# A change to a kernel

A Trainium2 kernel in raw Bass. Each change is traced through the code before it is run; then its result is given, and at the end why.

## The inputs

From the reference program:

~~~python
D_MODEL = 1024
BATCH = 1
SEQ = 256
DEPTH = 1
NSA_HEADS = 8
NSA_KV_GROUPS = 2
NSA_HPG = NSA_HEADS // NSA_KV_GROUPS
NSA_HEAD_DIM = 64
CMP_BLOCK = 32
CMP_STRIDE = 16
CMP_HIDDEN = 256
SLC_BLOCK = 64
SLC_COUNT = 16
WINDOW = 512
Q_BLOCK = 128
ROPE_THETA = 500000.0
ROPE_DIM = NSA_HEAD_DIM // 4
RET_HEADS = 4
RET_HEAD_DIM = 128
RET_CHUNK = 128
RET_ROT_BASE = 10000.0
MLP_HIDDEN = 4 * D_MODEL
NORM_EPS = 1e-6
NEG = -1e30
BIG = 1e30
NSA_Q_W = NSA_HEADS * NSA_HEAD_DIM
NSA_KV_W = NSA_KV_GROUPS * NSA_HEAD_DIM
RET_W = RET_HEADS * RET_HEAD_DIM
IN_SIZES = (NSA_Q_W, NSA_KV_W, NSA_KV_W, NSA_KV_W, NSA_KV_W, NSA_KV_W, NSA_KV_W, 3 * NSA_HEADS,
            RET_W, RET_W, RET_W, RET_W, D_MODEL, D_MODEL)
IN_WIDTH = sum(IN_SIZES)
MEM_LEN = 256
EPS = 1e-6
CHUNK = 64
SSD_D_INNER = D_MODEL
SSD_HEAD_DIM = 64
SSD_HEADS = SSD_D_INNER // SSD_HEAD_DIM
SSD_GROUPS = 2
SSD_STATE = 128
SSD_CONV = 4
SSD_CONV_CH = SSD_D_INNER + 2 * SSD_GROUPS * SSD_STATE
DT_MIN = 1e-3
def setup_inputs(seed=0):
    out = dict(first_inputs(seed))
    for name, value in second_inputs(seed + 1).items():
        if name != "x":
            out[name + "_2"] = value
    return out
def setup_inputs(seed=0):
    import zlib
    import numpy as np
    out = dict(_drawn_inputs(seed))
    spreads = {}
    factors = {'norm_mix': 2.808,
     'cmp_pos_k': 8.0,
     'cmp_pos_v': 2.811,
     'norm_mix_2': 2.838,
     'ssd_conv_b_2': 4.543,
     'ssd_norm_2': 5.445,
     'gla_b_a_2': 8.0,
     'gla_norm_2': 8.0,
     'norm_xattn_2': 8.0,
     'norm_mem_2': 8.0,
     'norm_ffn_2': 12.1,
     'norm_final_2': 8.011,
     'ssd_D_2': 8.0}
    for name, (base, spread) in spreads.items():
        noise = np.random.default_rng([zlib.crc32(name.encode()), seed]).standard_normal(out[name].shape)
        drawn = base * np.exp(spread * noise) if base else spread * noise
        out[name] = __import__('jax').numpy.asarray(drawn.astype(out[name].dtype))
    for name, factor in factors.items():
        out[name] = (out[name] * factor).astype(out[name].dtype)
    return out
~~~

## The kernel

This version passes the check below. Parts that the changes do not touch are left out, as marked.

~~~python
import math
from collections import deque, namedtuple
from contextlib import ExitStack
import numpy as np
import concourse.bass as bass
import concourse.mybir as mybir
F32 = mybir.dt.float32
F32R = mybir.dt.float32r
I32 = mybir.dt.int32
ALU = mybir.AluOpType
ACT = mybir.ActivationFunctionType
AX = mybir.AxisListType
P = 128
D = 1024
# ... lines 15 to 21 left out
CONSTS = dict(upper=128, after=128, causal=128, cmask=30, crow=2, inv=72, keep=256, strips=32, own=8, decay=1024)
# ... lines 23 to 26 left out
SEMS = (
    "x00", "x01", "x10", "x11", "gain", "ident", "consts", "decay", "cols", "rows", "pos", "w1k", "w1v", "w2k", "w2v", "wa2", "mem", "out",
    "pe", "hi", "lo",
    "act_step", "dve_step", "pool_step",
    "final_col", "gain2", "sumsq", "zsq", "rstd", "z", "zrstd", "mlp_rstd", "x_scale", "spread", "xT_hi", "xT", "y",
    "zeros", "red", "trig", "q_rot", "r_rot", "gsig", "again", "no_keys", "win_end", "windows", "pc_sub", "pc_exp", "pc", "nmax", "weighed",
    "ret_sq", "ret_rstd", "ret", "oT_hi", "retT_hi", "gates", "mix", "mix_hi", "mixT", "up", "up_hi", "upT",
    "qk_hi", "qk", "w_sums", "u_sums", "us_hi", "usT", "first_product", "joined",
    "pad", "conv_in", "conv", "silu", "gated", "Aexp", "dt", "soft_e", "soft_exp", "soft_sq", "soft", "a", "a_twice", "narrow", "sel", "cs_hi", "decays", "X", "Xd", "Xd_hi", "Xd_parts", "E",
    "y_sq", "y_sum", "y_rstd", "y_out", "yT_gain", "yT_hi", "yT", "la", "la_min", "la_ln", "bcum", "bexp", "qt", "kt",
    "klast", "khexp", "kh", "dec", "e2", "r", "o_sum", "o_rstd", "o_out", "oT2_hi", "oT2",
    "px_max", "px", "mk_hi", "mk_lo", "mv_hi", "qx_hi", "pxT_hi", "ox_hi", "last_row", "before", "last_sum", "out_act", "out_rows",
)
Group = namedtuple("Group", "bank at use")
class Tile:
    def __init__(self, i, srcs, k, n, raw, h, l):
        self.i, self.srcs, self.k, self.n = i, srcs, k, n
        self.raw, self.h, self.l = raw, h, l
        self.slot = self.load = self.before = None
        self.sums = self.nth_sums = None
        self.release = None
def offsets(sizes):
    at, out = 0, {}
    for name, n in sizes.items():
        out[name] = (at, n)
        at += n
    return out, at
def bc(v, axis, shape):
    return v.unsqueeze(axis).to_broadcast(shape)
def halves(v):
    return v.rearrange("p (s n) -> p s n", s=2)
def chunks(v, n):
    return v.rearrange("p (c n) -> p c n", c=n)
class Room:
    def __init__(self, tensor, at):
        self.tensor, self.at = tensor, at
    def take(self, n):
        self.at += n
        assert self.at <= ROOM, self.at
        return self.tensor[:, self.at - n:self.at]
def build(nc, a, out):
    with ExitStack() as ctx:
        def sbuf(name, shape, dt=F32):
            return ctx.enter_context(nc.sbuf_tensor(name, shape, dt))
# ... lines 71 to 85 stand in the diff
        taken = [ctx.enter_context(nc.semaphore(f"s_taken{b}")) for b in range(8)]
        block = ctx.enter_context(nc.Block())
        def table(tensor, sizes):
            at, _ = offsets(sizes)
            return lambda n: tensor[:, at[n][0]:at[n][0] + at[n][1]]
        const, col, row = table(consts, CONSTS), table(cols, COLS), table(rows, ROWS)
        early = offsets(CONSTS)[0]["decay"][0]
        upper, after = const("upper"), const("after")
        def f32(at, n):
            return room[:, at:at + n]
        def pair(at, c):
            return [room_r[:, at + i * 256 * c:at + (i + 1) * 256 * c].rearrange("p (c n) -> p c n", c=c)
                    for i in range(2)]
        nstat = 0
        def stat(n):
            nonlocal nstat
            nstat += n
            assert nstat <= 256
            return ssq[:, nstat - n:nstat]
        xT = pair(0, 8)
        norm_gain = {MIX: "norm_mix", MLP: "norm_mlp", MIX2: "norm_mix_2", MEM: "norm_mem_2",
                     XATTN: "norm_xattn_2", FFN: "norm_ffn_2"}
        sq_of = {MIX: 0, MLP: 1, MIX2: 2, MEM: 3, XATTN: 4, FFN: 5, "final": 6}
        sums = [[[stat(1) for _ in range(2)] for _ in range(2)] for _ in sq_of]
        rstd2 = [stat(2) for _ in sq_of]
        rstd = [[v[:, t:t + 1] for t in range(2)] for v in rstd2]
        zsums = [[stat(1) for _ in range(2)] for _ in range(2)]
        zsq, zboth, zrstd = ([stat(1) for _ in range(2)] for _ in range(3))
        mlp_rstd, x_scale, x_minus = stat(2), stat(2), stat(2)
        gain2 = final_col[:, 8:16]
        sum_D = stat(1)
        last_sums = [stat(1), stat(1), stat(1)]
        nth_rstd = {MIX: 0, MLP: 1, MEM: 2, XATTN: 3, FFN: 4, "final": 5}
        z = f32(24576, 2048).rearrange("p (t n) -> p t n", t=2)
        r1 = Room(room, 8192)
        tmp_all = r1.take(2048)
        tmp = [tmp_all[:, 512 * i:512 * i + 512] for i in range(4)]
        qkv = r1.take(2 * 1560).rearrange("p (t n) -> p t n", t=2)
        sin, cos = (r1.take(144).rearrange("p (t f) -> p t f", t=2) for _ in range(2))
        half_of = lambda g: slice(64 * g, 64 * g + 64)
        KC, VC, KS, VS, KW, VW, NG = 8, 11, 14, 17, 20, 22, 24
        heads = qkv[:, :, 0:64 * NG].rearrange("p t (h d) -> p t h d", d=64)
        rqk_all = r1.take(2048)
        ang, posf = rqk_all[:, 0:144].rearrange("p (t f) -> p t f", t=2), rqk_all[:, 144:146]
# ... lines 130 to 139 left out
        k_parts = [room_r[:, at_sig1 + i:at_sig1 + i + 512].rearrange("p (b n) -> p b n", b=2) for i in (3072, 3584)]
# ... lines 141 to 154 left out
        def probs_of(p):
            nk = P * (p // 4 + 1)
            return big[:, p % 2, 0:4 * nk].rearrange("p (g b n) -> p g b n", g=2, b=2)
# ... lines 158 to 172 left out
        r2 = Room(room, 8192)
# ... lines 174 to 183 left out
        cs, sel = room_r[:, 8448:8704], room_r[:, 8704:8720]
# ... lines 185 to 217 left out
        Xd_parts = [room_r[:, at_ke:at_ke + 1024], room_r[:, at_Xd:at_Xd + 1024]]
        CB_parts = [room_r[:, 8720:8976].rearrange("p (g n) -> p g n", g=2),
                    room_r[:, at_Xd + 1024:at_Xd + 1792].rearrange("p (g n) -> p g n", g=2)[:, :, P:256]]
        dec = r2.take(16)
        dec3 = dec.rearrange("p (h c) -> p h c", c=4)
        tmpg = chunks(big[:, 0, :], 4)
# ... lines 224 to 228 left out
        mv = [room_r[:, i:i + 2048].rearrange("p (t n) -> p t n", t=2) for i in (at_sig, 14336)]
        qx = chunks(room_r[:, at_sig + 2048:at_sig + 4096], 8)
        qx_rest = [chunks(room_r[:, i:i + 512], 2) for i in (at_a1, at_a1 + 512, at_sig + 4096, at_sig + 4608)]
        px = f32(12288, 2048).rearrange("p (t h n) -> p t h n", t=2, h=4)
        pxT = [room_r[:, i:i + 2048].rearrange("p (h m n) -> p h m n", h=4, m=2) for i in (0, 2048)]
# ... lines 234 to 243 left out
        def tensor(e):
            count, uses, fifo, seen = 0, [0] * 8, deque(range(8)), {}
            def need(sem, n):
                if seen.get(id(sem), 0) < n:
                    seen[id(sem)] = n
                    e.wait_ge(sem, n)
# ... lines 250 to 258 left out
            def neighbours():
                free = list(fifo)
                b = next(b for n in range(2, 9) for b in sorted(free[:n]) if b + 1 in free[:n])
                for own in (b, b + 1):
                    fifo.remove(own)
                    fifo.appendleft(own)
# ... lines 265 to 303 left out
            def fm(name, w, c0, cn, hT, ready, first=0, paired=False):
                K = w.shape[0] // P
                for q0 in range(256 * first, cn, 256):
                    nb = min(256, cn - q0)
                    own = [weight(w[k0 * P:(k0 + 4) * P, c0 + q0:c0 + q0 + nb], 4, nb, paired) for k0 in range(0, K, 4)]
                    b = bank()
                    for c in range(0, nb, P):
                        ps = psum[:, b, 2 * c:2 * c + 256]
                        for k0, t in zip(range(0, K, 4), own):
# ... lines 313 to 327 left out
                    own[-1].release = count
                    yield
            def tm(name, w, c0, cn, hT, ready, ahead=False, first=0):
                K = w.shape[0] // P
                depths = [2] * (K // 2)
                for b0 in range(512 * first, cn, 512):
                    nb = min(512, cn - b0)
                    own = [bank(), bank()]
# ... lines 336 to 338 left out
                    for deep, next_deep in zip(depths, depths[1:] + [0]):
# ... lines 340 to 342 left out
                        def product(t, of, part, begins=False, ends_=False):
                            for k in ks:
                                ready(k, t)
                                last = e.matmul(psum[:, own[t], 0:nb], hT[of][:, k, t * P:t * P + P], part[:, k - k0, :],
# ... lines 347 to 356 left out
                        else:
                            for t in range(2):
# ... lines 359 to 361 left out
                                ends(product(t, 0, w_.l, False, True), (name, b0 // 512, t), own[t])
# ... lines 363 to 368 left out
            def first_block(name, w):
                own, n = [bank(), bank()], 512
                def product(w_, k0, t, of, part, begins=False, ends_=False):
                    for k in range(k0, k0 + w_.k):
                        last = e.matmul(psum[:, own[t], :], xT[of][:, k, t * P:t * P + P], part[:, k - k0, :],
# ... lines 374 to 403 left out
                        product(w_, k0, t, 0, w_.h)
                    if k0 < 6:
                        need(s["lo"], w_.i + 1)
                        for t in range(2):
                            product(w_, k0, t, 0, w_.l)
                    for t in range(2):
                        if k0 == 4:
                            need(s["xT"], 3 + t)
                        last = product(w_, k0, t, 1, w_.h)
                    if k0 < 6:
                        w_.release = done(last)
                    yield
                need(s["lo"], w_.i + 1)
                for t in range(2):
                    ends(product(w_, 6, t, 0, w_.l, False, True), (name, 0, t), own[t])
                w_.release = count
                yield
            def narrow_in_strips():
                b = bank()
                need(s["narrow"], 32)
                out_of(*(("turn", MIX2, t, q) for t, q in BLOCKS))
                for k in range(8):
                    r = 32 * (k % 4)
                    last = e.matmul(psum[r:r + 32, b, 0:256], narrow[:, k, :], big[:, :, k * P:k * P + P],
                                    start=k < 4, stop=k >= 4)
                ends(last, "strips", b)
            def strips_added():
                out_of("strips")
                b = bank()
                for t in range(2):
                    last = group(psum[:, b, 16 * t:16 * t + 16],
                                 [(in_strips[:, t * P:t * P + P], const("strips")[:, 16:32])])
                ends(last, "dt", b)
                b = bank()
                for i in range(2):
                    last = group(psum[64 * i:64 * i + 16, b, 0:256], [(const("strips")[:, 0:16], in_strips)])
                ends(last, "a1", b)
            def step(n=1):
                for _ in range(n):
                    next(fill, None)
            def chain(*gens):
                for g in gens:
                    yield from g
            def run(*gens):
                for _ in chain(fill, *gens):
                    pass
            def turn(name, ins):
# ... lines 451 to 457 stand in the diff
            def turn_mem(t, q):
                need(s["mem"], 16)
                turn(("turn", MEM, t, q), [mem[:, t, 512 * q + P * j:512 * q + P * j + P] for j in range(4)])
            def spread_rstd(n, u):
                b = bank()
                need(s["spread"], n)
                for t in range(2):
                    last = e.transpose(psum[:, b, t * P:t * P + P], rows_rstd[:, t * P:t * P + P], ident)
                ends(last, ("spread", u), b)
            def lead(first, hT, ready):
                own = [bank() for _ in first]
                for k0 in (0, 4):
                    for (name, q, w, c0), b in zip(first, own):
                        w_ = weight(w[k0 * P:(k0 + 4) * P, c0 + 256 * q:c0 + 256 * q + 256], 4, 256)
                        need(s["hi"], w_.i + 1)
                        for c in (0, P):
                            ps, ks = psum[:, b, 2 * c:2 * c + 256], range(k0, k0 + 4)
                            for k in ks:
                                ready(k)
                                wh = w_.h[:, k - k0, c:c + P]
                                e.matmul(ps, wh, hT[0][:, k, :], start=k + c == 0, stop=False)
                                e.matmul(ps, wh, hT[1][:, k, :], start=False, stop=False)
                            need(s["lo"], w_.i + 1)
                            for k in ks:
                                last = e.matmul(ps, w_.l[:, k - k0, c:c + P], hT[0][:, k, :], start=False, stop=k == 7 and c == P)
                            if c and k0:
                                ends(last, (name, q), b)
                                w_.release = count
                            elif c:
                                w_.release = done(last)
                            yield
            def after_residual(u, name, first):
                units = lead(first, xT, x_ready(u))
                for t in range(2):
                    out_of((name, 1, t))
                    turn_x(u, t, 1)
                    next(units)
                for _ in units:
                    pass
            def residual(u, name, gen):
                for n, _ in enumerate(gen):
                    if n == 5:
                        where["tail", u] = Group(None, count, None)
                    if n == 4:
# ... lines 502 to 508 left out
            def idle(n):
                zeros = junk[:, 0:P]
# ... lines 511 to 585 left out
            def scores(p):
# ... lines 587 to 589 left out
                own = neighbours()
                for n, (a, b) in enumerate(((0, 0), (0, 1), (1, 0))):
                    for g in range(2):
                        r = half_of(g)
                        last = e.matmul(halves(psum[:, own[g], 0:2 * nk]), q_parts[a][r, i, t * P:t * P + P],
                                        k_parts[b][r, :, 0:nk], start=n == 0, stop=n == 2)
                        if n == 2:
                            ends(last, ("S", p, g), own[g])
# ... lines 598 to 677 left out
            run(fm(("first", 0), a["w_proj_a"][0], 0, D, nsaT, lambda k: out_of(("O", 0), ("O", 1)), paired=True),
                fm(("second", 0), a["w_proj_b"][0], 0, D, retT, lambda k: out_of(("retT", 0), ("retT", 1))))
            residual(MLP, "wo", tm("wo", a["w_out"][0], 0, D, mixT[0], mixed_ready(0)))
            def mlp(u, n, up, w_down):
                own = [bank() for _ in range(4)]
# ... lines 683 to 688 left out
                def down_by_sums(q):
# ... lines 690 to 693 left out
                    c12, c11, c21 = psum[:, own[0], low], psum[:, own[0], high], psum[:, own[1], high]
# ... lines 695 to 724 left out
                def down(q, h):
# ... lines 726 to 730 left out
                    def rounded(t):
                        ps, tok = psum[:, own[2 * h + t], :], slice(t * P, t * P + P)
# ... lines 733 to 740 left out
                    def with_rests(t):
                        for k in range(2):
                            last = e.matmul(psum[:, own[2 * h + t], :], uh[:, k, t * P:t * P + P], w_.l[:, k, :], start=False,
# ... lines 744 to 746 left out
                    if q == n - 1:
                        for t in range(2):
                            rounded(t)
                            need(s["lo"], w_.i + 1)
                            ends(with_rests(t), (("down", u), h, t), own[2 * h + t])
# ... lines 752 to 767 left out
                if u:
                    return last_outputs([(q, weight(w_down[256 * q:256 * q + 256, 512:D], 2, 512)) for q in range(n - 3, n)],
                                        own, n)
# ... lines 771 to 778 left out
            def last_outputs(last_tiles, own, n):
                need(s["upT"], 16 + n)
                last_own = bank()
                for t, c, ps in ((0, slice(0, 512), psum[:, own[2], :]), (1, slice(0, 256), psum[:, own[3], 0:256]),
# ... lines 783 to 793 left out
                    else:
                        ends(last, (("down", 1), 1, t), own[2 + t])
# ... lines 796 to 810 left out
            fill = chain(tm("z", w2, 0, 1024, xT, x_ready(MIX2)), fm("gq", w2, 2576, 512, xT, x_ready(MIX2)),
                         fm("gk", w2, 3088, 512, xT, x_ready(MIX2)), tm("gv", w2, 3600, 1024, xT, x_ready(MIX2)),
                         tm("r", w2, 4624, 1024, xT, x_ready(MIX2)), fm("sig2", w2, 5664, 2048, xT, x_ready(MIX2)),
                         fm(("first", 1), a["w_up_ssd_2"][0], 0, D, yT, lambda k: need(s["yT"], 4)))
# ... lines 815 to 901 left out
            own = [bank() for _ in range(2)]
            for c in range(2):
                for i in range(2):
                    h, strip = 2 * i + c, slice(64 * i, 64 * i + 16)
                    last = group(psum[:, own[i], 256 * c:256 * c + 256], [(wa2[strip, h * P:h * P + P], a1T[strip, :])])
                    if c:
                        ends(last, ("la", i), own[i])
# ... lines 909 to 951 left out
            run(fm(("second", 1), a["w_up_gla_2"][0], 0, D, oT, lambda k: need(s["oT2"], 4)))
            spread_rstd(6, MEM)
            residual(XATTN, "wo2", tm("wo2", a["w_o_2"][0], 0, D, mixT[1], mixed_ready(1)))
            wkv = a["w_xkv_2"][0]
            fill = chain(fm("mk", wkv, 0, D, memT, x_ready(MEM)), tm("mv", wkv, D, D, memT, x_ready(MEM)))
# ... lines 957 to 961 left out
            queries = fm("qx", a["w_xq_2"][0], 0, D, xT, x_ready(XATTN))
            for _ in queries:
                pass
# ... lines 965 to 996 left out
            residual(FFN, "xo", tm("xo", a["w_xo_2"][0], 0, D, oxT, lambda k, t: out_of(("ox", k // 2))))
# ... lines 998 to 1008 left out
        def scalar(e):
            hi, steps, behind, behind_at = 0, 0, iter(()), NEVER
            def step(inst):
                nonlocal steps
                steps += 1
                inst.then_inc(s["act_step"], 1)
            def settle():
                e.wait_ge(s["act_step"], steps)
# ... lines 1017 to 1037 left out
            def put_behind(gen):
                nonlocal behind, behind_at
                assert behind_at == NEVER
# ... lines 1041 to 1048 left out
                e.wait_ge(taken[where[name].bank], where[name].use)
            def copy_out(dst, src, name, f=ACT.Copy, scale=None):
                full(name)
                emptied(e.activation(dst, src, f, scale=scaled(*scale) if scale else 1.0), name)
            nsum = 0
            def sum_of(v, t, q, u):
                nonlocal nsum
                if nsum >= 2:
                    e.wait_ge(s["sumsq"], nsum - 1)
                h = 512 * (nsum % 2)
                nsum += 1
                e.activation(junk[:, h:h + 512], v[:, t, 512 * q:512 * q + 512], ACT.Square, accum_out=sums[sq_of[u]][t][q],
                             scale=1 / 32).then_inc(s["sumsq"], 1)
            def rounds(u, q, eager=False, ts=(0, 1)):
                for t in ts:
                    name = ("turn", u, t, q)
                    if not eager or (t and u == XATTN):
                        full(name)
                    out_of(name)
                    e.activation(dst_of[u][0][:, 4 * q:4 * q + 4, t * P:t * P + P],
                                 chunks(big[:, t, 512 * q:512 * q + 512], 4), ACT.Copy).then_inc(s["xT_hi"], 1)
            def mixed(u, sig):
                for q in range(4):
                    full((("second", u), q))
                    e.wait_ge(s["mix"], 4 * u + q + 1)
                    e.activation(mixT[u][0][:, 2 * q:2 * q + 2, :], sig[:, 8 + 2 * q:10 + 2 * q, :], ACT.Copy).then_inc(s["mix_hi"], 1)
            def residual(name, u):
                for q in range(2):
                    for t in range(2):
                        full((name, q, t))
                        if u == "final":
                            out_of((name, q, t))
                            sum_of(x, t, q, u)
                    if u != "final":
                        rounds(u, q, q == 1)
                        if q:
                            until(where["turn", u, 1, 1].at + 1)
                        for t in range(2):
                            sum_of(x, t, q, u)
            def gates(sig, name):
                for q in range(8):
                    yield where[name, q].at + 2
                    out_of((name, q))
                    v = sig[:, 2 * q:2 * q + 2, :]
                    e.activation(v, v, ACT.Sigmoid).then_inc(s["gates"], 1)
            xin = a["x"].rearrange("b (t p) d -> p (b t) d", p=P)
            e.dma_start(x[:, 0, 0:512], xin[:, 0, 0:512]).then_inc(s["x00"], 16)
            e.dma_start(cols[:, 0:8], a["cols"][:, 0:8]).then_inc(s["gain"], 16)
            def scaled(u, t):
                if u == MIX2:
                    e.wait_ge(s["zrstd"], t + 1)
                    return zrstd[t]
                e.wait_ge(s["rstd"], 2 * nth_rstd[u] + t + 1)
                return rstd[sq_of[u]][t]
            round_tile()
            rounds(MIX, 0, True)
            round_tile()
            round_tile()
            e.dma_start(cols[:, 8:], a["cols"][:, 8:]).then_inc(s["cols"], 16)
            round_tile()
            rounds(MIX, 1, True)
            round_tile()
            for q in range(2):
                e.wait_ge(s[f"x0{q}"], 16)
                sum_of(x, 0, q, MIX)
            round_tile()
            e.dma_start(posi[:, :], a["pos"]).then_inc(s["pos"], 16)
            e.dma_start(consts[:, 0:early], a["consts"][:, 0:early]).then_inc(s["consts"], 16)
            for q in range(2):
                e.wait_ge(s[f"x1{q}"], 16)
                sum_of(x, 1, q, MIX)
            def qkv_out(blk):
                for t in range(2):
                    v = psum[:, where["qkv", blk, t].bank, :]
                    if blk == 0:
                        o = heads[:, t, 0:8, :].rearrange("p (h g) d -> p g h d", g=2)
                        v = v.rearrange("p (g h d) -> p g h d", g=2, d=64)
                    elif blk == 1:
                        o = qkv[:, t, 64 * KC:64 * KW].rearrange("p (n c) -> p n c", c=192)[:, :, 0:P]
                        v = v.rearrange("p (n c) -> p n c", c=P)
                    else:
                        o, v = qkv[:, t, 64 * KW:64 * NG + 24], v[:, 0:280]
                    copy_out(o, v, ("qkv", blk, t), scale=(MIX, t))
            qkv_out(0)
            qkv_out(1)
            for i, (tab, red) in enumerate(((sin, tmp[2]), (cos, tmp[3]))):
                e.wait_ge(s["red"], i + 1)
                e.activation(tab, red[:, 0:144].rearrange("p (t f) -> p t f", t=2), ACT.Sin).then_inc(s["trig"], 1)
            qkv_out(2)
            def tm_out(dst, name, blocks, u, f=ACT.Copy):
                for blk in range(blocks):
                    for t in range(2):
                        g = where[name, blk, t]
                        yield g.at
                        e.wait_ge(s["pe"], g.at)
                        e.activation(dst[:, t, 512 * blk:512 * blk + 512], psum[:, g.bank, :], f,
# ... lines 1145 to 1225 left out
            for p in range(8):
# ... lines 1227 to 1229 left out
                if p in (4, 6):
                    t = (p - 4) // 2
                    full(("RO", t))
                    for h in range(4):
                        e.activation(junk[:, 512 * t + h * P:512 * t + h * P + P], psum[:, where["RO", t].bank, h * P:h * P + P], ACT.Square,
# ... lines 1235 to 1358 left out
            def y_squares(t, g):
# ... lines 1360 to 1364 left out
                e.activation(junk[:, 512 * (n % 2):512 * (n % 2) + 512], xs[:, t, 512 * g:512 * g + 512], ACT.Square,
# ... lines 1366 to 1414 left out
            for j in range(4):
                full(("o", j))
                for c in range(2):
                    e.activation(junk[:, 512 * (j % 2) + 256 * c:512 * (j % 2) + 256 * c + 256], psum[:, where["o", j].bank, 256 * c:256 * c + 256], ACT.Square,
# ... lines 1419 to 1494 left out
            e.activation(junk[:, 512:768], x[:, 1, 512:768], ACT.Square, accum_out=sums[sq_of["final"]][1][1],
# ... lines 1496 to 1498 left out
            e.activation(x[:, 0, 0:512], big[:, 0, 0:512], ACT.Copy, scale=rstd[sq_of["final"]][0]).then_inc(s["out_act"], 1)
# ... lines 1500 to 1503 left out
            e.activation(x[:, 0, 512:D], big[:, 0, 512:D], ACT.Copy, scale=rstd[sq_of["final"]][0]).then_inc(s["out_act"], 1)
            full("last")
            e.wait_ge(s["rstd"], 2 * nth_rstd["final"] + 2)
            e.activation(x[:, 1, 0:512], big[:, 1, 0:512], ACT.Copy, scale=rstd[sq_of["final"]][1]).then_inc(s["out_act"], 1)
            e.wait_ge(s["out_act"], 3)
            e.dma_start(o[:, 1, 0:512], x[:, 1, 0:512]).then_inc(s["out"], 16)
            assert hi == len(tiles)
        block.scalar(scalar)
        def vector(e):
            lo, steps, behind, behind_at = 0, 0, iter(()), NEVER
            def step(inst):
                nonlocal steps
                steps += 1
                inst.then_inc(s["dve_step"], 1)
            def settle():
                e.wait_ge(s["dve_step"], steps)
# ... lines 1520 to 1537 left out
            def put_behind(gen):
                nonlocal behind, behind_at
                assert behind_at == NEVER
# ... lines 1541 to 1592 left out
            def block_of(t, q):
                return chunks(big[:, t, 512 * q:512 * q + 512], 4)
# ... lines 1595 to 1673 left out
            e.memset(junk[:, 0:P], 0.0).then_inc(s["zeros"], 1)
            e.wait_ge(s["gain"], 16)
# ... lines 1676 to 1716 left out
            def rotate(o1, o2, i1, i2, c, sn, shape, sem, tmp=tmp):
                n = int(np.prod(shape[1:]))
                names = " ".join("abc"[:len(shape) - 1])
                v = [y[:, 0:n].rearrange(f"p ({names}) -> p {names}", **dict(zip("abc", shape[1:]))) for y in tmp]
# ... lines 1721 to 1761 left out
            e.wait_ge(s["cols"], 16)
            for i, pe_col in enumerate(("pe_k", "pe_v")):
# ... lines 1764 to 1766 left out
                src = bass.AP(A.tensor, A.offset, [list(A.ap[0]), [1, 16], [128, 2], [8, 15]])
# ... lines 1768 to 1775 left out
            emptied(tt(vc[0:120, :].rearrange("p (h d) -> p h d", d=64), bc(bank_of("vc")[0:120, 0:64], 1, [120, 8, 64]),
                       bc(const("own")[0:120, :], 2, [120, 8, 64]), ALU.mult), "vc")
# ... lines 1778 to 1925 left out
            tt(sel, ident[:, 0:16], ident[:, 32:48], ALU.add).then_inc(s["sel"], 1)
# ... lines 1927 to 2086 left out
            def o_T(j):
# ... lines 2088 to 2090 left out
                gain = col("gla_norm_2").unsqueeze(1).unsqueeze(3).to_broadcast([P, 2, 2, P])
                by_two = lambda v: v.rearrange("p (i j n) -> p i j n", i=2, j=2)
                emptied(tt(by_two(o), by_two(bank_of(name)), gain, ALU.mult), name)
# ... lines 2094 to 2179 left out
            name, gain = ("down", 1), row("norm_final_2")
# ... lines 2181 to 2188 left out
            for t in range(2):
                out_of((name, 0, t))
                tt(big[:, t, 0:512], x[:, t, 0:512], gain[:, 0:512], ALU.mult).then_inc(s["last_row"], 1)
            for t in range(2):
                emptied(add(1, t), (name, 1, t))
            part, rest_ = x[:, 1, 512:768], x[:, 1, 768:D]
            out_of((name, 1, 0))
            tt(big[:, 0, 512:D], x[:, 0, 512:D], gain[:, 512:D], ALU.mult).then_inc(s["last_row"], 1)
            out_of((name, 1, 1))
            tt(big[:, 1, 512:768], part, gain[:, 512:768], ALU.mult).then_inc(s["last_row"], 1)
# ... lines 2199 to 2202 left out
            e.tensor_tensor_reduce(junk[:, 768:D], rest_, rest_, 1 / D, last_sums[2], ALU.mult, ALU.add, sum_D).then_inc(s["last_sum"], 1)
            tt(big[:, 1, 768:D], rest_, gain[:, 768:D], ALU.mult).then_inc(s["last_row"], 1)
            e.wait_ge(s["rstd"], 2 * nth_rstd["final"] + 2)
            e.wait_ge(s["last_row"], 5)
            ts(x[:, 1, 512:D], big[:, 1, 512:D], rstd[sq_of["final"]][1], ALU.mult).then_inc(s["out_rows"], 1)
            assert lo == len(tiles)
        block.vector(vector)
        def gpsimd(e):
            steps = 0
            def step(inst):
                nonlocal steps
                steps += 1
                inst.then_inc(s["pool_step"], 1)
            def settle():
                e.wait_ge(s["pool_step"], steps)
            def rsqrt(o, sem):
                settle()
                e.tensor_tensor(o, o, half[:, 0:o.shape[-1]], ALU.pow).then_inc(s[sem], 1)
            def normed(after_, order):
                for t in range(2):
                    s0, s1 = sums[sq_of[after_]][t]
                    e.wait_ge(s["sumsq"], 4 * sq_of[after_] + order[t])
                    step(e.tensor_scalar(rstd[sq_of[after_]][t], s0, s1, EPS, ALU.add, ALU.add))
                    rsqrt(rstd[sq_of[after_]][t], "rstd")
            def spread(u, r, after):
                if after:
                    e.wait_ge(taken[where[after].bank], where[after].use)
                for t in range(2):
                    e.tensor_copy(rows_rstd[:, t * P:t * P + P], r[t].to_broadcast([P, P])).then_inc(s["spread"], 1)
            def up_sums_of(u, q):
                n = nth_sums[u][q]
                v, o = tmps[q % 4].rearrange("p k (t n) -> p (k t) n", t=2), chunks(u_sums[n % 2], 4)
                if n >= 2:
                    e.wait_ge(s["usT"], n - 1)
                step(e.tensor_tensor(o[:, 0:2, :], v[:, 0:4:3, :], bc(v[:, 1, :], 1, [P, 2, P]), ALU.subtract))
                settle()
                step(e.tensor_tensor(o[:, 2, :], o[:, 1, :], v[:, 0, :], ALU.add))
                settle()
                e.tensor_tensor(o[:, 3, :], v[:, 2, :], o[:, 2, :], ALU.subtract).then_inc(s["u_sums"], 1)
            def all_up_sums(u):
                for q in by_sums[u]:
                    if u:
                        e.wait_ge(taken[where["prod", q].bank], where["prod", q].use)
                    else:
                        e.wait_ge(s["up"], q + 1)
                    up_sums_of(u, q)
            def rsqrt_mean(o, ss, n, sem):
                step(e.tensor_scalar(o, ss, 1.0 / n, EPS, ALU.mult, ALU.add))
                rsqrt(o, sem)
            step(e.memset(half[:, :], -0.5))
            normed(MIX, (2, 4))
            e.wait_ge(s["rstd"], 2)
            spread(MIX, rstd[sq_of[MIX]], None)
            e.memset(kTc, 0.0).then_inc(s["no_keys"], 1)
            for i in range(2):
                e.memset(win_b[i][:, 480:482], 0.0).then_inc(s["win_end"], 1)
            e.dma_start(final_col[:, 0:8], a["norm_final"].rearrange("(c p) -> p c", p=P),
                        allow_slow_non_contiguous=True).then_inc(s["final_col"], 16)
            for h in range(2):
                e.dma_start(w2k[:, :, h, :], a["cmp_k_w2"][0].rearrange("(c p) n -> p c n", p=P)).then_inc(s["w2k"], 16)
            e.dma_start(w2v[:, :, :], a["cmp_v_w2"][0].rearrange("(c p) n -> p c n", p=P)).then_inc(s["w2v"], 16)
            for i in range(2):
                c = slice(256 * i, 256 * i + 256)
                e.dma_start(wa2[64 * i:64 * i + 16, c], a["gla_w_a2_2"][0][:, c]).then_inc(s["wa2"], 16)
            e.wait_ge(s["final_col"], 16)
            e.wait_ge(s["cols"], 16)
            e.tensor_tensor(gain2, final_col[:, 0:8], col("norm_mix_2"), ALU.mult).then_inc(s["gain2"], 1)
            for t in range(2):
                e.wait_ge(s["ret_sq"], 4 * t + 4)
                rsqrt_mean(rrs[:, 4 * t:4 * t + 4], rss[:, 4 * t:4 * t + 4], P, "ret_rstd")
            for name in ROWS:
                v = a[name] if name.startswith("norm_final") else a[name][0]
                e.dma_start(row(name), v.partition_broadcast(P)).then_inc(s["rows"], 16)
            normed(MLP, (3, 4))
            for t in range(2):
                r = rstd[sq_of[MLP]][t]
                e.wait_ge(s["rstd"], 2 * nth_rstd[MLP] + t + 1)
                e.tensor_tensor(mlp_rstd[:, t:t + 1], r, r, ALU.mult).then_inc(s["mlp_rstd"], 1)
            all_up_sums(0)
            e.wait_ge(s["xT"], 4 * MIX2 + 4)
            for i, c0 in enumerate((5648, 2560)):
                e.dma_start(narrow[:, :, 16 * i:16 * i + 16],
                            a["w_in_2"][0][:, c0:c0 + 16].rearrange("(k p) n -> p k n", p=P)).then_inc(s["narrow"], 16)
            e.memset(craw[:, :, 0:3], 0.0).then_inc(s["pad"], 1)
            for t in range(2):
                s0, s1 = sums[sq_of[MIX2]][t]
                r, sq, both, rr = rstd[sq_of[MIX2]][t], zsq[t], zboth[t], zrstd[t]
                e.wait_ge(s["sumsq"], 4 * sq_of[MIX2] + 3 + t)
                step(e.tensor_scalar(r, s0, s1, EPS, ALU.add, ALU.add))
                settle()
                step(e.tensor_tensor(r, r, half[:, 0:1], ALU.pow))
                settle()
                step(e.tensor_tensor(sq, r, r, ALU.mult))
                e.wait_ge(s["zsq"], 3 + t)
                step(e.tensor_tensor(both, zsums[t][0], zsums[t][1], ALU.add))
                settle()
                step(e.tensor_scalar(rr, both, sq, EPS, ALU.mult, ALU.add))
                settle()
                step(e.tensor_tensor(rr, rr, half[:, 0:1], ALU.pow))
                settle()
                e.tensor_tensor(rr, rr, r, ALU.mult).then_inc(s["zrstd"], 1)
            e.wait_ge(s["zrstd"], 2)
            spread(MIX2, zrstd, ("sig", 7))
            e.wait_ge(s["soft_sq"], 1)
            step(e.tensor_scalar(p_, s2_, 1 / 17, None, ALU.mult))
            for n in (15, 13, 11, 9, 7, 5, 3):
                settle()
                step(e.tensor_scalar(p_, p_, 1 / n, None, ALU.add))
                settle()
                step(e.tensor_tensor(p_, p_, s2_, ALU.mult))
            settle()
            step(e.tensor_scalar(p_, p_, 2.0, 2.0, ALU.mult, ALU.add))
            settle()
            e.tensor_tensor(p_, p_, s_, ALU.mult).then_inc(s["soft"], 1)
            for j in range(4):
                e.wait_ge(s["y_sq"], j + 1)
                rsqrt_mean(yrs[:, j:j + 1], yss[:, j:j + 1], 512, "y_rstd")
            for j in range(4):
                e.wait_ge(s["o_sum"], 2 * j + 2)
                rsqrt_mean(grs[:, 2 * j:2 * j + 2], gss[:, 2 * j:2 * j + 2], 256, "o_rstd")
            normed(MEM, (2, 4))
            e.wait_ge(s["rstd"], 2 * nth_rstd[MEM] + 2)
            spread(MEM, rstd[sq_of[MEM]], ("sig2", 7))
            normed(XATTN, (3, 4))
            e.wait_ge(s["rstd"], 2 * nth_rstd[XATTN] + 2)
            for v, f in ((x_scale, 1 / 16), (x_minus, -1 / 16)):
                e.tensor_scalar(v, rstd2[sq_of[XATTN]], f, None, ALU.mult).then_inc(s["x_scale"], 1)
            normed(FFN, (3, 4))
            e.wait_ge(s["rstd"], 2 * nth_rstd[FFN] + 2)
            spread(FFN, rstd[sq_of[FFN]], ("mk", 3))
            all_up_sums(1)
            of, n = sums[sq_of["final"]], 4 * sq_of["final"]
            before_0, before_1, before_D = last_sums
            e.wait_ge(s["sumsq"], n + 2)
            step(e.tensor_scalar(before_0, of[0][0], EPS, None, ALU.add))
            step(e.tensor_scalar(before_1, of[1][0], EPS, None, ALU.add))
            settle()
            e.wait_ge(s["sumsq"], n + 3)
            r = rstd[sq_of["final"]][0]
            step(e.tensor_tensor(r, of[0][1], before_0, ALU.add))
            settle()
            e.tensor_tensor(r, r, half[:, 0:1], ALU.pow).then_inc(s["rstd"], 1)
            e.wait_ge(s["sumsq"], n + 4)
            e.tensor_tensor(before_D, of[1][1], before_1, ALU.add).then_inc(s["before"], 1)
            e.wait_ge(s["last_sum"], 1)
            e.tensor_tensor(rstd[sq_of["final"]][1], sum_D, half[:, 0:1], ALU.pow).then_inc(s["rstd"], 1)
        block.gpsimd(gpsimd)
        def sync(e):
            xin = a["x"].rearrange("b (t p) d -> p (b t) d", p=P)
            e.dma_start(ident, a["ident"]).then_inc(s["ident"], 16)
            e.dma_start(x[:, 1, 0:512], xin[:, 1, 0:512]).then_inc(s["x10"], 16)
            w1_behind = {7: 0, 9: 1, 11: 2, 12: 3, 17: 4, 18: 5, 19: 6, 21: 7}
            for t in loaded:
                if t.before:
                    e.wait_ge(s["lo"], t.before.i + 1)
                    if t.before.sums:
                        e.wait_ge(s["w_sums"], t.before.sums.nth_sums)
                for to, v in t.srcs:
                    e.dma_start(to, v).then_inc(landed[t.slot], 16)
                if t.i == 2:
                    for half_ in range(2):
                        e.dma_start(x[:, half_, 512:], xin[:, half_, 512:]).then_inc(s[f"x{half_}1"], 16)
                n = w1_behind.get(t.i)
                if n is not None:
                    name, to, w1 = ("w1k", w1k, a["cmp_k_w1"][0]) if n < 4 else ("w1v", w1v, a["cmp_v_w1"][0])
                    j = 4 * (n % 4)
                    e.dma_start(to[:, j:j + 4, :], w1[j * P:(j + 4) * P, :].rearrange("(k p) n -> p k n", p=P)).then_inc(s[name], 16)
            o = out.rearrange("b (t p) d -> p (b t) d", p=P)
            for t, (name, n) in enumerate((("out_act", 2), ("out_rows", 1))):
                e.wait_ge(s[name], n)
                e.dma_start(o[:, t, 512:D], x[:, t, 512:D]).then_inc(s["out"], 16)
            e.wait_ge(s["out"], 64)
        block.sync(sync)
def shape_constants():
    i = np.arange(P)
    v = {}
    v["upper"] = i[:, None] <= i[None, :]
    v["after"] = i[:, None] > i[None, :]
    v["causal"] = np.where(i[None, :] <= i[:, None], 0.0, NEG)
    end = 16 * np.arange(15) + 31
    tok = i[:, None] + P * np.arange(2)[None, :]
    v["cmask"] = np.where(end[None, None, :] <= tok[:, :, None], 0.0, NEG).reshape(P, 30)
    v["crow"] = tok >= 31
    lg = np.log(1.0 - np.exp2(-5.0 - np.arange(4)))
    rel = np.arange(256)[None, :] - i[:, None]
    v["decay"] = np.concatenate([np.where(rel >= 0, np.exp(g * np.maximum(rel, 0)), 0.0) * P ** -0.5 for g in lg], 1)
    v["inv"] = np.tile(np.array(INV_BITS, np.uint32).view(np.float32)[None, :], (P, 1))
    v["strips"] = i[:, None] % 32 == np.arange(32)[None, :]
    pairs = 4 * (np.arange(8) % 2) + np.arange(8) // 2
    v["own"] = i[:, None] // 15 == pairs[None, :]
    v["keep"] = np.tile((np.arange(256) % 64 != 0)[None, :], (P, 1))
    return np.ascontiguousarray(np.concatenate([np.asarray(v[n], np.float32) for n in CONSTS], 1))
INV_BITS = [
    0x3f800000, 0x3e4693b0, 0x3d1a08c9, 0x3beef752, 0x3ab95d24, 0x398fc8f8, 0x385f10cb, 0x372d07a6, 0x3f800000,
    0x3f5dafd6, 0x3f3ff911, 0x3f263de0, 0x3f0ff59a, 0x3ef953ce, 0x3ed7e89a, 0x3ebaf81a, 0x3ea1e89b, 0x3e8c3503,
    0x3e72d422, 0x3e5247ed, 0x3e361887, 0x3e1db040, 0x3e088d77, 0x3dec7fd5, 0x3dcccccc, 0x3db15978, 0x3d99940d,
    0x3d84fe4c, 0x3d6655c1, 0x3d477640, 0x3d2cba16, 0x3d159348, 0x3d0186e2, 0x3ce054d1, 0x3cc2434e, 0x3ca83989,
    0x3c91ad3a, 0x3c7c4d30, 0x3c5a7bf1, 0x3c3d330e, 0x3c23d70a, 0x3c0de12e, 0x3bf5b9ad, 0x3bd4ca16, 0x3bb8449a,
# ... lines 2401 to 2407 left out
def kernel(**inputs):
# ... lines 2409 to 2413 left out
    cols = {n: by_column(get[n]) for n in ("norm_mix", "norm_mlp", "norm_mix_2", "ssd_norm_2", "gla_norm_2",
                                            "norm_xattn_2", "norm_mem_2", "norm_ffn_2")}
    cols["conv_w"] = get["ssd_conv_w_2"].reshape(4, 12, P).transpose(2, 1, 0).reshape(P, 48)
    cols["conv_b"] = by_column(get["ssd_conv_b_2"])
    cols["gla_b"] = by_column(get["gla_b_a_2"])
    cols["pe_k"] = by_column(get["cmp_pos_k"])
    cols["pe_v"] = by_column(get["cmp_pos_v"])
    arrays = {n: np.ascontiguousarray(get[n]) for n in WEIGHTS}
    arrays["cols"] = np.ascontiguousarray(np.concatenate([cols[n] for n in COLS], 1))
    arrays["pos"] = np.ascontiguousarray(get["positions"].reshape(2, P).T)
    arrays["consts"] = shape_constants()
    arrays["ident"] = np.eye(P, dtype=np.float32)
    nc = bacc.Bacc("TRN2", target_bir_lowering=False, num_devices=1)
    aps = {n: nc.dram_tensor(f"in_{n}", v.shape, mybir.dt.from_np(v.dtype), kind="ExternalInput").ap()
           for n, v in arrays.items()}
    out = nc.dram_tensor("out_0", (1, 256, D), F32, kind="ExternalOutput").ap()
# ... lines 2430 to 2432 left out
~~~

## The check

Each version is built for the chip and then run in the instruction-level simulator with its race detector on. The run must end, and the outputs must be finite and agree with the reference within bounds. A version can fail by a data race, a semaphore race, a deadlock, NaN or inf, wrong values, a read of memory that it has not written, or a refusal by the build. The simulator fills memory that was never written with NaN and refuses most reads of bytes that still belong to an earlier tile.

## Change 1, to the kernel above

~~~diff
--- before.py
+++ after.py
@@ -71,15 +71,26 @@
         raws, parts = sbuf("raws", [P, RAW, TILE]), sbuf("parts", [P, PARTS, 2, TILE], F32R)
         consts, cols = sbuf("consts", [P, offsets(CONSTS)[1]]), sbuf("cols", [P, offsets(COLS)[1]])
         rows, posi = sbuf("rows", [P, offsets(ROWS)[1]]), sbuf("posi", [P, 2], I32)
-        x, big = sbuf("x", [P, 2, D]), sbuf("big", [P, 2, D])
+        def sbuf_both(name, shape):
+            with nc.sbuf_tensor(name, shape, F32) as v:
+                pass
+            return v, sbuf(name + "_r", shape, F32R)
+        x, x_r = sbuf_both("x", [P, 2, D])
+        big, big_r = sbuf_both("big", [P, 2, D])
         w2k, w2v, wa2 = sbuf("w2k", [P, 2, 2, 64]), sbuf("w2v", [P, 2, 64]), sbuf("wa2", [80, 512])
-        ident_, junk, half, ssq = sbuf("ident", [P, P]), sbuf("junk", [P, D]), sbuf("half", [P, 16]), sbuf("ssq", [P, 256])
+        ident_, ident_r = sbuf_both("ident", [P, P])
+        junk, half, ssq = sbuf("junk", [P, D]), sbuf("half", [P, 16]), sbuf("ssq", [P, 256])
         rows_rstd = sbuf("rows_rstd", [P, 256])
         final_col = sbuf("final_col", [P, 16])
         ident = ident_[:, :]
         with nc.sbuf_tensor("room", [P, ROOM], F32) as room:
             pass
         room_r = sbuf("room_r", [P, ROOM], F32R)
+        def one_pass(v):
+            for own, view in ((x, x_r), (big, big_r), (room, room_r)):
+                if v.tensor.name == own.name:
+                    return bass.AP(view, v.offset, v.ap)
+            assert False
         psum = ctx.enter_context(nc.psum_tensor("ps", [P, 8, 512], F32))
         s = {n: ctx.enter_context(nc.semaphore("s_" + n)) for n in SEMS}
         landed = [ctx.enter_context(nc.semaphore(f"s_landed{i}")) for i in range(RAW)]
@@ -451,7 +462,7 @@
                 b = bank()
                 need(s["ident"], 16)
                 for i, v in enumerate(ins):
-                    last = e.transpose(psum[0:v.shape[1], b, i * P:(i + 1) * P], v, ident)
+                    last = e.transpose(psum[0:v.shape[1], b, i * P:(i + 1) * P].bitcast(F32R), one_pass(v), ident_r[:, :])
                 ends(last, name, b)
             def turn_x(u, t, q):
                 turn(("turn", u, t, q), [x[:, t, 512 * q + P * j:512 * q + P * j + P] for j in range(4)])
~~~

### Trace

1. The diff, in order.
 - Hunk 1a adds `sbuf_both`. It opens an F32 tensor, closes it, then opens an F32R tensor `name + "_r"` of the same shape that stays open.
 - It is used for `x`/`x_r` and `big`/`big_r`, both [128, 2, 1024], and `ident_`/`ident_r`, [128, 128]. `junk`, `half` and `ssq` keep their shapes and order.
 - Hunk 1b adds `one_pass(v)`. It maps an access pattern on `x`, `big` or `room` to the same offset and steps on the F32R name, and asserts otherwise.
 - Hunk 2 changes the transpose in `turn`: PSUM output bitcast to F32R, input through `one_pass`, identity `ident_r[:, :]`. Bank, semaphore `ident` and group name are unchanged.

2. Do the paired names cover the same bytes? In `sbuf_both` the first tensor is released before the second is taken, and nothing is allocated between. `x` needs 2·1024·4 = 8192 bytes per partition and `x_r` the same; `big` likewise 8192; `ident` 512. F32R is 4 bytes per element, so size and alignment agree. The passing kernel already depends on this pattern: `room` is opened and closed, `room_r` follows, and `f32(at, n)` reads through one while `pair` reads through the other. The next allocation after each pair starts after the live F32R tensor, so `big` cannot land on `x`. Footprint growth is zero, since the F32 half of each pair is released.

3. Does anything fall between two halves of a pair? `x, x_r = sbuf_both(...)` completes both before `big, big_r`. The `with nc.sbuf_tensor(name, shape, F32) as v: pass` inside `sbuf_both` runs to its end before `sbuf(name + "_r", ...)`. No third tensor can claim those bytes.

4. Who writes the bytes behind each new name before its first read?
 - `ident_r`: `e.dma_start(ident, a["ident"]).then_inc(s["ident"], 16)` on sync writes the bytes under `ident`, and `turn` has `need(s["ident"], 16)` before the loop. One DMA, one wait for the full 16, which the Trainium skill's DMA page gives as the point where all data has landed.
 - `x_r`: the four x loads raise `x00`, `x10`, `x01`, `x11`, and later residual adds on VectorE rewrite x. The waits sit before `turn` or in `out_of`, which the diff leaves in place. Where MIX is first turned the lines are left out, but the diff removes no wait there.
 - `big_r`: written under `big`, same bytes.
 - `room_r` through `mem`: `need(s["mem"], 16)` precedes `turn` in `turn_mem`.
 No instruction writes `x_r`, `big_r` or `ident_r` under that name. Memory that holds written bytes is not unwritten because a second handle names it; `room` and `room_r` share bytes the same way.

5. Index arithmetic of `one_pass`. For `turn_x(u, 1, 1)`, j = 0, the slice is `x[:, 1, 512:640]`: offset 1024 + 512 = 1536, row 2048 elements, 128 wide. With j = 3 it is 1920 to 2047, the end of the row. For t = 0, q = 0, j = 0 the offset is 0. `x_r` has the same shape and element size, so partition step 2048 and offset 1536 name the same elements. For `mem`, a view of `room` should match the third pair; its definition is left out. The constructor call has the three arguments that `bass.AP(A.tensor, A.offset, [...])` has.

6. Can `assert False` be reached? Printed callers are `turn_x` (x) and `turn_mem` (mem). Other callers of `turn` are left out, so no buffer outside the three can be shown. An input in F32R under the name `room_r` would hit the assert, yet it would have been paired with F32 `ident` before. None is visible.

7. Operand legality. All three operands are now F32R: input, identity, output. The Trainium skill's PSUM page says that transposes write the input dtype uncast, so input and output dtype should be equal, and here they are. The output is still 4 bytes per element, so 4 columns groups of 128 fill 512 fp32 = 2048 bytes, one bank, unchanged. The pair-of-slots rule concerns 1- and 2-byte elements only. A builder check may want F32R operands to come from a producer that rounds. `x` is filled by DMA and VectorE in F32; under the name `x_r` there is no producer at all. Whether such a check follows names or bytes, the Trainium skill does not say. `room_r` mixes rounding producers under its own name with F32 ones under `room`. This stays the open risk, with no printed line deciding it.

8. Are values kept? The readers of the turned bank need full fp32: `rounds` copies `big` into `dst_of[u][0]` as the rounded half, and the second half carries the rest. If the transpose rounded to F32R, the bits it dropped would be lost before the split. A transpose moves elements, and "uncast" on the PSUM page supports unchanged bits. F32R and F32 have the same 4-byte encoding. An ordinary F32R product would round; the call is `e.transpose`, not `e.matmul`, so the movement path applies. For 0/1 identity entries no rounding arises either way.

9. Readers of the bank. They take `psum` as F32 by their own views; the bitcast touches only the writer's access pattern. Bank lending through `bank()` and `ends(last, name, b)` is the same, so `taken[b]` counts are unchanged and no bank is written earlier relative to its waits. A shorter transpose on TensorE cannot overtake its own semaphores: completion signals remain on `last`.

10. Other accesses. `spread_rstd` still uses `ident` in F32, and `tt(sel, ident[:, 0:16], ident[:, 32:48], ALU.add)` reads F32. `narrow_in_strips` reads `big` as before. Write-after-read protection of `x` and `big` rests on bank and group counts, none of which is removed. Races on `x` and `big` depend on bytes, and the byte ranges read are exactly the old ones.

11. Weighing. Layout, offsets, ordering and bank use all close. The riskiest new access is the F32R read of bytes written as F32, through `ident_r` and `x_r`; `need(s["ident"], 16)` and the adjacent allocation in `sbuf_both` close its contents, and the uncast transpose closes its values. What remains is a possible refusal by a producer check, with rounding in transposition a smaller second. The forecast is that the version passes.

Verdict before the run: it passes the check (chance of passing: 72 in 100).

### Result

The version read memory that it had not written, or went out of bounds.

~~~text
RuntimeError: Attempt to read data for sbuf tensor ident_r (id: 20) accessed memory that's potentially conflicting with
  - ident (line 75, 
~~~

## Why change 1 failed

Another version passed the same check. Against the failing version (the hunks that bear on the fault; 3 others are left out):

~~~diff
--- before.py
+++ after.py
@@ -71,26 +71,15 @@
         raws, parts = sbuf("raws", [P, RAW, TILE]), sbuf("parts", [P, PARTS, 2, TILE], F32R)
         consts, cols = sbuf("consts", [P, offsets(CONSTS)[1]]), sbuf("cols", [P, offsets(COLS)[1]])
         rows, posi = sbuf("rows", [P, offsets(ROWS)[1]]), sbuf("posi", [P, 2], I32)
-        def sbuf_both(name, shape):
-            with nc.sbuf_tensor(name, shape, F32) as v:
-                pass
-            return v, sbuf(name + "_r", shape, F32R)
-        x, x_r = sbuf_both("x", [P, 2, D])
-        big, big_r = sbuf_both("big", [P, 2, D])
+        x, big = sbuf("x", [P, 2, D]), sbuf("big", [P, 2, D])
         w2k, w2v, wa2 = sbuf("w2k", [P, 2, 2, 64]), sbuf("w2v", [P, 2, 64]), sbuf("wa2", [80, 512])
-        ident_, ident_r = sbuf_both("ident", [P, P])
-        junk, half, ssq = sbuf("junk", [P, D]), sbuf("half", [P, 16]), sbuf("ssq", [P, 256])
+        ident_, junk, half, ssq = sbuf("ident", [P, P]), sbuf("junk", [P, D]), sbuf("half", [P, 16]), sbuf("ssq", [P, 256])
         rows_rstd = sbuf("rows_rstd", [P, 256])
         final_col = sbuf("final_col", [P, 16])
         ident = ident_[:, :]
         with nc.sbuf_tensor("room", [P, ROOM], F32) as room:
             pass
         room_r = sbuf("room_r", [P, ROOM], F32R)
-        def one_pass(v):
-            for own, view in ((x, x_r), (big, big_r), (room, room_r)):
-                if v.tensor.name == own.name:
-                    return bass.AP(view, v.offset, v.ap)
-            assert False
         psum = ctx.enter_context(nc.psum_tensor("ps", [P, 8, 512], F32))
         s = {n: ctx.enter_context(nc.semaphore("s_" + n)) for n in SEMS}
         landed = [ctx.enter_context(nc.semaphore(f"s_landed{i}")) for i in range(RAW)]
@@ -460,9 +449,9 @@
                     pass
             def turn(name, ins):
                 b = bank()
-                need(s["ident"], 16)
+                need(s["ident"], 1)
                 for i, v in enumerate(ins):
-                    last = e.transpose(psum[0:v.shape[1], b, i * P:(i + 1) * P].bitcast(F32R), one_pass(v), ident_r[:, :])
+                    last = e.transpose(psum[0:v.shape[1], b, i * P:(i + 1) * P], v, ident)
                 ends(last, name, b)
             def turn_x(u, t, q):
                 turn(("turn", u, t, q), [x[:, t, 512 * q + P * j:512 * q + P * j + P] for j in range(4)])
~~~

The identity is written under one tensor name and read under another. `sbuf_both` opens `ident`, closes it at `pass`, then opens `ident_r` on what are meant to be the same 128·4 = 512 bytes per partition. At run time `e.dma_start(ident, a["ident"])` writes those bytes as `ident`. After `need(s["ident"], 16)`, `turn` reads them through `ident_r[:, :]`. No printed line writes anything under `ident_r`. The deciding rule is in the check's description, which refuses most reads of bytes that still belong to an earlier tile, and the message applies it: a read for `ident_r` conflicts with `ident`. The wait orders the accesses but does not change the owner. `x_r` and `big_r` are filled only under `x` and `big`.

The passing version deletes `sbuf_both`, `ident_r` and `one_pass`, and transposes `v` with `ident` in F32. That removes the cross-name read by giving up the F32R view. The diff also lowers `need(s["ident"], 16)` to `need(s["ident"], 1)`. The hunks left out may change what raises `ident`; the message names the conflicting owner, not a missing wait, so this line does not bear on the fault. If the identity still came by the same DMA, a wait for 1 would not show that all its data had landed.

A chip has no tensor names. The bytes are the same and the full 16 has arrived, which the Trainium skill's DMA page gives as the sign that all data has landed. This refusal is therefore the checker's only. What an F32R transpose does to the values is not run.

On a chip. Only the checker objects to this; by the code and the pages no harm to the result on a chip follows (not run).

The trace in hindsight. Step 4 went wrong. It found that "No instruction writes `x_r`, `big_r` or `ident_r` under that name", then dismissed this with "Memory that holds written bytes is not unwritten because a second handle names it; `room` and `room_r` share bytes the same way." That answers the never-written half of the rule and skips the half about bytes that belong to an earlier tile.

Step 2 had prepared the error by saying the passing kernel "already depends on this pattern". `room` and `room_r` do share an allocation, but the printed uses do not show a datum written as `room` and read as `room_r`: `sel` is a `room_r` view and is written as such, while `z` and `px` are `room` views. Sharing space over time is not reading across names. Following one datum, from `e.dma_start(ident, ...)` to `ident_r[:, :]`, would have shown the refusal.

Step 7 saw the missing producer again, but treated it only as a possible build refusal. Step 8's claim that values survive in F32R rests on the word "uncast" and is not run. Step 11 repeats step 4's error where it says that the wait and the adjacent allocation "close its contents": they settle timing and address, not which name the bytes belong to.

To carry over. When a change adds a second tensor name over bytes of a closed allocation, check for each datum that the name that reads it also wrote it; here the simulator refused a read under `ident_r` of bytes written as `ident`, although the semaphore wait had been met.
